# A change to a kernel

A Trainium2 kernel in raw Bass. Each change is traced through the code before it is run; then its result is given, and at the end why.

## The inputs

From the reference program:

~~~python
D_MODEL = 1024
BATCH = 1
SEQ = 256
DEPTH = 2
N_MIXERS = 2
HEAD_DIM = 64
MEM_LEN = 256
MEM_HEADS = 4
MEM_WIDTH = MEM_HEADS * HEAD_DIM
MIX_WIDTH = D_MODEL - MEM_WIDTH
CONV_WIDTH = 31
MOBA_HEADS = MIX_WIDTH // HEAD_DIM
MOBA_BLOCK = 256
MOBA_TOPK = 3
Q_CHUNK = 64
N_GROUPS = 4
EXPERTS_PER_GROUP = 8
EXPERT_TOPK = 2
D_EXPERT = 512
LN_EPS = 1e-5
DEEPNORM_ALPHA = (2 * DEPTH) ** 0.25
DEEPNORM_BETA = (8 * DEPTH) ** -0.25
N_CONV_LAYERS = (DEPTH + 1) // 2
N_MOBA_LAYERS = DEPTH // 2
ROPE_THETA = 10000.0
NORM_EPS = 1e-6
Q_BLOCK = 128
BIG = 1e9
NSA_HEADS = 8
NSA_KV_GROUPS = 2
NSA_HEADS_PER_GROUP = NSA_HEADS // NSA_KV_GROUPS
CMP_BLOCK = 32
CMP_STRIDE = 16
CMP_HIDDEN = 256
SLC_BLOCK = 64
SLC_TOPK = 16
WINDOW = 512
NSA_WIDTH = NSA_HEADS * HEAD_DIM
NSA_KV_WIDTH = NSA_KV_GROUPS * HEAD_DIM
DIFF_HEADS = 4
DIFF_QK_WIDTH = DIFF_HEADS * 2 * HEAD_DIM
DIFF_V_DIM = 2 * HEAD_DIM
DIFF_WIDTH = DIFF_HEADS * DIFF_V_DIM
SGU_CHUNK = 128
SGU_GROUPS = 4
SGU_WIDTH = 512
def setup_inputs(seed=0):
    out = dict(first_inputs(seed))
    for name, value in second_inputs(seed + 1).items():
        if name != "x":
            out[name + "_2"] = value
    return out
def setup_inputs(seed=0):
    import zlib
    import numpy as np
    out = dict(_drawn_inputs(seed))
    spreads = {}
    factors = {'conv_ln_g': 5.135,
     'conv_ln_b': 3.993,
     'b_rg': 7.473,
     'b_re': 5.455,
     'cmp_pos_k_2': 34.195,
     'cmp_pos_v_2': 3.013,
     'diff_lk1_2': 5.392,
     'diff_lk2_2': 22.432,
     'sgu_norm_2': 7.36,
     'b_merge_2': 8.0,
     'diff_subln_2': 2.715}
    for name, (base, spread) in spreads.items():
        noise = np.random.default_rng([zlib.crc32(name.encode()), seed]).standard_normal(out[name].shape)
        drawn = base * np.exp(spread * noise) if base else spread * noise
        out[name] = __import__('jax').numpy.asarray(drawn.astype(out[name].dtype))
    for name, factor in factors.items():
        out[name] = (out[name] * factor).astype(out[name].dtype)
    return out
~~~

## The kernel

This version passes the check below. Parts that the changes do not touch are left out, as marked.

~~~python
import math
import numpy as np
import concourse.bass as bass
from concourse import mybir
from collections import namedtuple
from contextlib import ExitStack
F = mybir.dt.float32
FR = mybir.dt.float32r
I32 = mybir.dt.int32
ACT = mybir.ActivationFunctionType
ALU = mybir.AluOpType
AX = mybir.AxisListType
D = 1024
T = 256
ALPHA = 4 ** 0.25
UNIT = 4096
SCALE = 64 ** -0.5
NEG = -1e30
CAP = 64
D_FF = 2816
def constants():
    c = {}
    p = np.arange(128)
    c["ident"] = np.eye(128)
    c["ones"] = np.ones((128, 128))
    c["before"] = (p[:, None] < p[None, :]).astype(float)
    c["upto"] = (p[:, None] <= p[None, :]).astype(float)
# ... lines 28 to 37 stand in the diff
    fold = np.eye(32)
    fold[30, 0:30] = 1.0
    c["fold"] = np.tile(fold, (4, 1))
    half = np.float32(10000.0) ** (-(np.arange(32, dtype=np.float32)) / np.float32(32))
    c["freq"] = half.astype(np.float32)[p % 32][:, None]
    n = np.arange(32)
    ok = np.stack([(n[None, :] < 15) & (n[None, :] * 16 + 31 <= (t * 128 + p)[:, None]) for t in range(2)], 1)
    c["rowok"] = ok[:, :, 0].astype(float)
    c["madd"] = np.where(ok, 0.0, NEG).reshape(128, 64)
    at, cols = {}, []
    k = 0
    for name, a in c.items():
        at[name] = (k, a.shape[1])
        cols.append(a.astype(np.float32))
        k += a.shape[1]
    return at, np.ascontiguousarray(np.concatenate(cols, 1))
class Paper:
    def then_inc(self, sem, by=1):
        return self
    def same(self, *a, **k):
        return self
    matmul = transpose = activation = tensor_copy = tensor_tensor = tensor_scalar = same
    scalar_tensor_tensor = reduce_max = reduce_sum = reciprocal = bn_stats = bn_aggr = same
    memset = dma_start = wait_ge = nop = same
class Seq:
    def __init__(self, done, known):
        self.done, self.known, self.names = done, known, {}
        self.n, self.e, self.seen, self.made = 0, Paper(), {}, 0
    def put(self, *key):
        self.n += 1
        self.names[key] = self.n
        return 1
    def name(self, *key):
        self.names[key] = self.n
    def at(self, *key):
        return 0 if self.known is None else self.known[key]
    def has(self, *key):
        return self.known is not None and key in self.known
    def wait_ge(self, sem, value):
        if value > self.seen.get(id(sem), 0):
            self.e.wait_ge(sem, value)
            self.seen[id(sem)] = value
    def own(self, but=0):
        self.wait_ge(self.done, self.n - but)
class Unit:
    def __init__(self, src, a, n, slot, halves=1):
        self.src, self.halves, self.slot = src, halves, slot
        self.before, slot.unit, self.freed, self.after = slot.unit, self, None, None
        self.ap = slot.ap[:, 0:a * n].rearrange("p (a n) -> p a n", a=a)
        self.parts = [slice(h * a // halves, (h + 1) * a // halves) for h in range(halves)]
        self.nth = []
        for h in range(halves):
            slot.loads[h] += 1
            self.nth.append(slot.loads[h])
class Slot:
    def __init__(self, ap, *landed):
        self.ap, self.landed, self.loads, self.unit = ap, landed, [0, 0], None
class Piece:
    def __init__(self, k, unit, ap, hi, lo, before):
        self.k, self.unit, self.ap, self.before = k, unit, ap, before
        a, n = ap.shape[1], ap.shape[2]
        self.a = a
        self.hi, self.lo = (t[:, 0:a * n].rearrange("p (a n) -> p a n", a=a) for t in (hi, lo))
class Job:
    def __init__(self, tag, q, k, causal, buf, gate=None, lam=None, heads=2):
        self.tag, self.q, self.k, self.causal, self.heads = tag, q, k, causal, heads
        self.gate, self.lam = gate, lam
        self.before, self.value, self.need, self.need_a, self.banks, self.turns = None, None, None, None, None, None
        self.P, self.PT, self.sm, self.nm, self.r4 = buf
    def keys(self, t):
        return 128 * (t + 1) if self.causal else 256
def bc_mid(a, k):
    return a.unsqueeze(1).broadcast_to([a.shape[0], k, a.shape[1]])
def bc_end(a, k):
    return a.unsqueeze(len(a.shape)).broadcast_to([*a.shape, k])
def major(w, n0, n1):
    return w.rearrange("(p c) n -> p c n", p=128)[:, :, n0:n1]
def rows(w, n0, n1):
    return w.rearrange("(c p) n -> p c n", p=128)[:, :, n0:n1]
def two(a):
# ... lines 118 to 120 left out
def program(nc, I, out):
    const_at, const_np = constants()
    with ExitStack() as ctx:
# ... lines 124 to 130 left out
        pe_done, act_done, dve_done, pool_done = (sem(x + "_done") for x in ("pe", "act", "dve", "pool"))
        cst_in, x_in, vec_in, route_in = (sem(x + "_in") for x in ("cst", "x", "vec", "route"))
        mem_in = [sem(f"mem{t}_in") for t in range(2)]
        gb_in, lam_in, gain_in, sgu_in = (sem(x + "_in") for x in ("gb", "lam", "gain", "sgu"))
# ... lines 135 to 148 left out
        GF = sb("GF", 32)[:, :].rearrange("p (l k c) -> p l k c", l=2, k=2)
        GN = sb("GN", 32)[:, :].rearrange("p (l k c) -> p l k c", l=2, k=2)
        W2 = sb("W2", 512)
        CS = sb("CS", 512)
        FLAG = sb("FLAG", 2, I32)
        NLAM = sb("NLAM", 2)[:, :]
        COS, SIN = CS[:, 0:256], CS[:, 256:512]
        ps = ctx.enter_context(nc.psum_tensor("ps", [128, 8, 512], F))
        banks = [ps[:, i, :] for i in range(8)]
        def C(name):
            k, n = const_at[name]
            return CST[:, k:k + n]
# ... lines 161 to 332 left out
        def tile(*key):
            return banks[tile_in[key]]
# ... lines 335 to 349 left out
        def a_split(pc, q):
# ... lines 351 to 354 left out
            a.e.activation(pc.hi[:, cs], pc.ap[:, cs], ACT.Copy).then_inc(act_done, a.put("hi", pc.k, q))
# ... lines 356 to 369 left out
        def p_feat(key, pc, n0, src, nk=8, bank=None, ready=None):
# ... lines 371 to 392 left out
        def a_second(dst, *key):
            a.wait_ge(pe_done, p.at(*key))
            a.e.activation(dst, tile(*key)[:, 256:512], ACT.Copy).then_inc(act_done, a.put(*key))
# ... lines 396 to 399 left out
        def p_toks(key, pc, t, src, cs=range(8), ready=None, bank=None, between=None, first=True, last=True):
# ... lines 401 to 413 left out
        def p_rows(key, pc, t, src, c0, bank=None, ready=None, first=False, last=False, cs=range(4)):
# ... lines 415 to 436 left out
        def a_transposed(tag, dst):
            for t in range(2):
                for c0 in (0, 4):
                    pv = tile(tag, t, c0).rearrange("p (c t) -> p c t", c=4)
                    a.wait_ge(pe_done, p.at(tag, t, c0))
                    a.e.activation(turned_part(dst[0], t, c0), pv, ACT.Copy).then_inc(act_done, a.put("hi", tag, t, c0))
# ... lines 443 to 504 left out
        def a_exp(j):
            for t in range(2):
                for h in range(2):
                    k = 2 * t + h
                    a.wait_ge(dve_done, v.at("max", j.tag, t))
                    if j.before:
                        a.wait_ge(pe_done, p.at("t", j.before.tag, 1))
                        a.wait_ge(dve_done, v.at("scale", j.before.tag))
                    a.e.activation(j.P[:, t, h, 0:j.keys(t)], score(j, t)[:, h, :], ACT.Exp, bias=j.nm[:, k:k + 1],
                                   scale=1.0, accum_out=j.sm[:, k:k + 1]).then_inc(act_done, a.put("s", j.tag, t))
        def v_normed(j):
# ... lines 516 to 518 left out
            v.e.reciprocal(j.r4, j.sm).then_inc(dve_done, v.put("scale", j.tag))
# ... lines 520 to 554 left out
        def a_turned(j):
            for t in range(2):
# ... lines 557 to 561 left out
                a.e.activation(j.PT[:, 0:j.heads, 0:nk, 128 * t:128 * t + 128], o,
                               ACT.Copy).then_inc(act_done, a.put("t", j.tag, t))
# ... lines 564 to 705 left out
        def act_memory():
            a.wait_ge(cst_in, 16)
            a.e.activation(EYE, C("ident"), ACT.Copy).then_inc(act_done, a.put())
            a.e.activation(UNSEEN, C("madd"), ACT.Copy).then_inc(act_done, a.put())
            a.e.activation(MASK, C("before"), ACT.Copy, scale=NEG).then_inc(act_done, a.put("mask"))
# ... lines 711 to 714 left out
            for t in range(2):
                a.wait_ge(pe_done, p.at("mv", t))
                a.e.activation(MV[:, t, :], tile("mv", t)[:, 0:256], ACT.Copy).then_inc(act_done, a.put("mv", t))
# ... lines 718 to 768 left out
        def a_head_upper(j):
            a.wait_ge(pe_done, p.at("out", j.tag))
            a.e.activation(y_part(0, j.part)[0], tile("out", j.tag)[:, 0:256], ACT.Copy).then_inc(act_done, a.put("upper", j.tag))
# ... lines 772 to 792 left out
        DWJ = DW.rearrange("p (j k) -> p j k", j=6)
# ... lines 794 to 844 left out
        def act_conv():
            def diag(n):
# ... lines 847 to 850 left out
                a.e.activation(DG[:, n % 8, :], C("ident"), ACT.Identity,
                               scale=DWJ[:, j, k:k + 1]).then_inc(act_done, a.put("tap", n))
            for s, n in enumerate(U_ORDER):
# ... lines 854 to 859 left out
                if n > 11:
                    a.wait_ge(pe_done, p.at("u", n))
                    a.e.activation(QM[0][:, n - 12, :], o, ACT.Copy, scale=SCALE).then_inc(act_done, a.put("u", n))
# ... lines 863 to 891 left out
            for t in range(2):
                ts = slice(128 * t, 128 * t + 128)
                for j in range(6):
                    a.wait_ge(dve_done, v.at("normed", j // 2, t))
                    g_, b_ = VT[:, 6 + j:7 + j], VT[:, 12 + j:13 + j]
                    a.e.activation(SIL[:, j, ts], HC[:, j, ts], ACT.Silu, bias=b_,
                                   scale=g_).then_inc(act_done, a.put("conv out", j, t))
# ... lines 899 to 1042 left out
        def act_moba():
# ... lines 1044 to 1051 left out
            for j in range(2):
                a.wait_ge(pe_done, p.at("qm", j))
                a.e.activation(QM[1][:, j, :], tile("qm", j)[:, 0:256], ACT.Copy,
                               scale=SCALE).then_inc(act_done, a.put("qm", j))
            a_next(f, 1)
            a_exp(jobs[0])
            for i in range(8):
# ... lines 1059 to 1062 left out
                if i < 6:
                    a.wait_ge(pe_done, p.at("q", i))
                    a.e.activation(MQ[:, i, :], tile("q", i)[:, 0:256], ACT.Copy, scale=SCALE).then_inc(act_done, a.put("q", i))
# ... lines 1066 to 1164 left out
        def act_raw(l, t):
# ... lines 1166 to 1173 left out
            a.e.activation(m.XP[t].rearrange("p (c d) -> p c d", c=8), x.rearrange("p (d c) -> p c d", c=8), ACT.Identity,
                           bias=small(f"shift{t}", 1), scale=s).then_inc(act_done, a.put("scaled", l, t))
            a.own()
            a.e.activation(m.X[0][:, t, :], m.XP[t], ACT.Copy).then_inc(act_done, a.put("x halves", l, t))
# ... lines 1178 to 1236 left out
        for l in range(2):
# ... lines 1238 to 1258 left out
            for name, shape in ROUTE.items():
                n = int(np.prod(shape))
# ... lines 1261 to 1292 left out
        def a_plain(dst, b, *key):
            a.wait_ge(pe_done, p.at(*key))
            a.e.activation(dst, b, ACT.Copy).then_inc(act_done, a.put(*key))
# ... lines 1296 to 1438 left out
        def act_gather(l, q):
            m = moes[l]
            for c in (2, 6):
                b = tile("xg", l, q, c).rearrange("p (k s) -> p k s", k=2)
                a.wait_ge(pe_done, p.at("xg", l, q, c))
                for k in range(2):
                    a.e.activation(m.XG[:, c + k, :], b[:, k, :], ACT.Identity, bias=GF[:, l, 1, c + k:c + k + 1],
                                   scale=GF[:, l, 0, c + k:c + k + 1]).then_inc(act_done, a.put("xg", l, q, c))
# ... lines 1447 to 1515 left out
        def act_down(l, pair):
# ... lines 1517 to 1520 left out
            for n in range(2):
                a.wait_ge(pe_done, p.at("down", l, pair, n))
                a.e.activation(m.Y[0][:, 512 * n:512 * n + 512], tile("down", l, pair, n), ACT.Identity, bias=0.0,
                               scale=weight(l, pair)).then_inc(act_done, a.put("down", l, pair, n))
# ... lines 1525 to 1629 left out
                if more:
                    dve_gather(l, pair // 2 + 1)
                dve_turn(l, pair)
                if 0 < pair < 15:
                    dve_back(l, pair - 1, 1)
                if more:
                    dve_places(l, pair // 2 + 1)
                if pair < 14:
                    dve_down(l, pair)
                if l == 0 and pair == 3:
                    dve_angles()
            some = over_flag(v, l)
            dve_down(l, 14)
            dve_back(l, 14, 0)
            dve_back(l, 14, 1)
            dve_down(l, 15, (0,))
            dve_down(l, 15, (1,))
            dve_back(l, 15, 0)
            dve_back_stats(0, 0)
            dve_back_stats(1, 0)
            dve_back(l, 15, 1)
            for t in range(2):
                dve_back_stats(t, 1)
            v.own()
            v.name("moe sum", l)
            dve_over(l, some)
            for t in range(2):
                v_layer_norm(f"ln2 {l}", t, 32 * (2 * l + 2), 2, X, dve_begin if l and t else None)
                v.name("moe out", l, t)
            v.name("end", "moe", l)
        def pool_angles():
            for l in range(2):
                if l:
                    g.wait_ge(dve_done, v.at("lam", 0))
                else:
                    g.wait_ge(pe_done, p.at("u", 2))
                for k, name in enumerate(("diff_lq1_2", "diff_lk1_2", "diff_lq2_2", "diff_lk2_2")):
                    g.e.dma_start(SIN[:, 64 * k:64 * k + 64], I[name][l].partition_broadcast(128)).then_inc(lam_in, 16)
            g.e.dma_start(COS.bitcast(I32), I["positions_2"][0].partition_broadcast(128)).then_inc(lam_in, 16)
        def dve_lam(l):
            lv = SIN.rearrange("p (k q d) -> p k q d", k=2, q=2)
            v.wait_ge(lam_in, 16 * (9 if l else 4))
            v.e.tensor_tensor(lv[:, :, 0, :], lv[:, :, 0, :], lv[:, :, 1, :], ALU.mult).then_inc(dve_done, v.put())
            v.own()
            v.e.reduce_sum(small("lam", 4)[:, 2 * l:2 * l + 2], lv[:, :, 0, :], AX.X).then_inc(dve_done, v.put("lam", l))
        def dve_angles():
            v.wait_ge(lam_in, 16 * 9)
            l4 = small("lam e", 4).rearrange("p (l k) -> p l k", k=2)
            v.wait_ge(act_done, a.at("lam"))
            v.e.tensor_tensor(NLAM, l4[:, :, 1], l4[:, :, 0], ALU.subtract).then_inc(dve_done, v.put())
            v.own()
            for l in range(2):
                v.e.tensor_scalar(NLAM[:, l:l + 1], NLAM[:, l:l + 1], -(0.8 - 0.6 * math.exp(-0.3 * l)), None,
                                  ALU.add).then_inc(dve_done, v.put())
            ang, kk = SIN, COS
            v.own()
            v.e.tensor_copy(ang, COS.bitcast(I32)).then_inc(dve_done, v.put())
            v.own()
            v.e.tensor_scalar(ang, ang, C("freq"), None, ALU.mult).then_inc(dve_done, v.put())
            v.own()
            v.e.tensor_scalar(kk, ang, 1.0 / (2 * math.pi), 12582912.0, ALU.mult, ALU.add).then_inc(dve_done, v.put())
            v.own()
            v.e.tensor_scalar(kk, kk, -12582912.0, None, ALU.add).then_inc(dve_done, v.put())
            c1 = 6.28125
            c2 = float(np.float32(np.round((2 * math.pi - c1) * 2 ** 20) / 2 ** 20))
            c3 = float(np.float32(2 * math.pi - c1 - c2))
            for c in (c1, c2, c3):
                v.own()
                v.e.scalar_tensor_tensor(ang, kk, -c, ang, ALU.mult, ALU.add).then_inc(dve_done, v.put())
            pi = float(np.nextafter(np.float32(math.pi), np.float32(0)))
            v.own()
            v.e.tensor_scalar(ang, ang, pi, -pi, ALU.min, ALU.max).then_inc(dve_done, v.put())
            v.own()
            v.e.tensor_scalar(kk, ang, math.pi / 2, -2 * math.pi, ALU.is_gt, ALU.mult).then_inc(dve_done, v.put())
            v.own()
            v.e.scalar_tensor_tensor(kk, ang, math.pi / 2, kk, ALU.add, ALU.add).then_inc(dve_done, v.put())
            v.own()
            v.e.tensor_scalar(kk, kk, pi, -pi, ALU.min, ALU.max).then_inc(dve_done, v.put("angles"))
        def act_angles():
            a.wait_ge(dve_done, v.at("lam", 1))
# ... lines 1710 to 1716 stand in the diff
        class Over:
            pass
        overs = []
        for l in range(2):
            o, m = Over(), moes[l]
            W0, W1, *_ = (x[:, :] for x in m.over)
            o.WB, o.XF = W0[:, 0:2048], W0[:, 2048:3072].rearrange("p (c s) -> p c s", c=8)
            o.Y = W0[:, 3072:4096]
            o.PQ, o.PW = W1[:, 0:128], W1[:, 128:256]
            o.G, o.GW, o.CT = (W1[:, k:k + 256].rearrange("p (t s) -> p t s", t=2) for k in (256, 512, 768))
            o.pq = o.PQ.rearrange("p (w t e) -> p w t e", w=2, t=2)
            o.flat = [x.rearrange("p (q e) -> p q e", e=32) for x in (o.PQ, o.PW)]
            o.gate, o.up, o.down = (I[w][l].rearrange("g e (p c) n -> (g e) p c n", p=128)
                                    for w in ("w_gate", "w_up", "w_down"))
            overs.append(o)
        def over_flag(s, l):
            s.wait_ge(dve_done, v.at("flag", l))
            return None if s.known is None else s.e.value_load(FLAG[0:1, l:l + 1], min_val=0, max_val=1)
        def over_ready(e, l):
            e.wait_ge(dve_done, v.at("moe sum", l))
            e.wait_ge(pe_done, p.at("back", l, 15))
            e.wait_ge(act_done, a.at("moe sum", l))
        def pe_over(l, some):
            o, m = overs[l], moes[l]
            if p.known is None:
                return
            e = p.e
            with e.If(some > 0):
                over_ready(e, l)
                for r in range(2):
                    with e.Fori(0, 32) as i:
                        step_in(p, "hotw")
                        for c in range(8):
                            for t in range(2):
                                for k in range(2):
                                    e.matmul(banks[c // 4][:, (c % 4) * 128:(c % 4) * 128 + 128],
                                             m.XC[k][:, t, c, :].bitcast(F), o.G[:, t, :], start=t == 0 and k == 0,
                                             stop=t == 1 and k == 1)
                        for t in range(2):
                            z = e.transpose(banks[2][:, t * 128:t * 128 + 128], o.GW[:, t, :], C("ident"))
                        z.then_inc(over["rows"], 1)
                        for b, x, come in ((3, "g", 0), (4, "u", 0)):
                            for hf in range(2):
                                wv = o.WB.rearrange("p (c n) -> p c n", c=4)
                                step_in(p, f"{x}{hf}in", 16)
                                for c in range(4):
                                    z = e.matmul(banks[b], o.XF[:, 4 * hf + c, :], wv[:, c, :],
                                                 start=hf == 0 and c == 0, stop=hf == 1 and c == 3)
                                z.then_inc(over[f"{x}{hf}"], 1)
                        step_in(p, "gated")
                        for c in range(4):
                            z = e.transpose(banks[5][:, c * 128:c * 128 + 128],
                                            m.H.rearrange("p (f c) -> p c f", c=4)[:, c, :], C("ident"))
                        z.then_inc(over["turn"], 1)
                        for hf in range(2):
                            wv = o.WB.rearrange("p (c n) -> p c n", c=2)
                            step_in(p, f"d{hf}in", 16)
                            for c in range(2):
                                for n in range(2):
                                    z = e.matmul(banks[6 + n], m.HT[:, 2 * hf + c, :], wv[:, c, n * 512:n * 512 + 512],
                                                 start=hf == 0 and c == 0, stop=hf == 1 and c == 1)
                            z.then_inc(over[f"d{hf}"], 1)
                        step_in(p, "y")
                        for n in range(2):
                            for t in range(2):
                                z = e.matmul(banks[2 * n + t], o.CT[:, t, :], o.Y[:, n * 512:n * 512 + 512], start=True,
                                             stop=True)
                        z.then_inc(over["back"], 1)
        def act_over(l, some):
            o, m = overs[l], moes[l]
            a.own()
            a.name("moe sum", l)
            if a.known is None:
                return
            e = a.e
            with e.If(some > 0):
                over_ready(e, l)
                for r in range(2):
                    with e.Fori(0, 32) as i:
                        wv = o.WB.rearrange("p (c n) -> p c n", c=4)
# ... lines 1797 to 1881 left out
        def v_scale(tag, t):
# ... lines 1883 to 1886 left out
            v.e.tensor_scalar(DR[:, t, :], C("ident"), r, None, ALU.mult).then_inc(dve_done, v.put("scale", tag, t))
        def p_folded(tag, t):
            sv = X[:, t, :].rearrange("p (d c) -> p c d", c=8)
            for c in range(8):
                k = c - c % 2
                b = tile(tag, k) if t or c % 2 else take((tag, k))
                p.wait_ge(dve_done, v.at("scale", tag, t))
# ... lines 1894 to 1897 left out
        def a_folded(tag, l, k):
            for c0 in range(0, 8, 2):
                a.wait_ge(pe_done, p.at(tag, c0))
                for c in (c0, c0 + 1):
                    a.e.activation(XT[0][:, c, :], tile(tag, c0)[:, 256 * (c % 2):256 * (c % 2) + 256], ACT.Identity, bias=0.0,
                                   scale=GN[:, l, k, c:c + 1]).then_inc(act_done, a.put("hi", tag, c0))
# ... lines 1904 to 1910 left out
        def act_begin():
            for t in range(2):
                a.wait_ge(dve_done, v.at("moe out", 1, t))
                a.own()
                a.e.activation(moes[1].J, X[:, t, :], ACT.Square, bias=0.0, scale=1.0,
# ... lines 1916 to 1921 left out
        def dve_begin(t):
# ... lines 1923 to 1930 left out
            v.e.tensor_scalar(DR[:, t, :], C("ident"), r, None, ALU.mult).then_inc(dve_done, v.put("scale", "begin", t))
        AREA = [B2[l][1] for l in range(2)]
        def ab(l, k, n):
            return AREA[l][:, k - 3072:k - 3072 + n]
        def pair_buffers(l, last):
            P = [ab(l, 3072 + 1024 * i, 1024).rearrange("p (t h k) -> p t h k", t=2, h=2) for i in range(2)]
            PT = [ab(l, k, 1024).rearrange("p (h k t) -> p h k t", h=2, k=2) for k in (5120, last)]
            return buffers(P, PT)
        B_OUT, B_FILL, B_ROPE = 5, 6, 7
# ... lines 1940 to 1942 left out
        for l in range(2):
            n = Nsa()
            n.QR = ab(l, 8192, 1024).rearrange("p (j t) -> p j t", j=4)
            n.QQ = ab(l, 9216, 1024).rearrange("p (j t) -> p j t", j=4)
            n.KS = ab(l, 10240, 1024).rearrange("p (g h t) -> p g h t", g=2, h=2)
            n.KW = ab(l, 11264, 1024).rearrange("p (g h t) -> p g h t", g=2, h=2)
            n.VS = ab(l, 12288, 256).rearrange("p (k d) -> p k d", k=2)
            n.VW = ab(l, 12544, 256).rearrange("p (k d) -> p k d", k=2)
            n.B = [ab(l, k, 512).rearrange("p (j m) -> p j m", j=16) for k in (3072, 3584)]
            n.HK = ab(l, 4096, 256)
            n.TR = ab(l, 4352, 512).rearrange("p (g c r n) -> p g c r n", g=2, c=2, r=4)
            n.RAW = [ab(l, 4864, 256), WORK[:, 3072:3328]]
            n.TMP2, n.GV, n.TMP = ab(l, 5120, 256), ab(l, 5632, 256), ab(l, 12800, 512)
            n.VTT = [ab(l, 5376, 256), ab(l, 5888, 256)]
            n.KC = ab(l, 6400, 128).rearrange("p (g h n) -> p g h n", g=2, h=2)
            n.VC = ab(l, 6528, 512).rearrange("p (g r d) -> p g r d", g=2, r=2)
            n.PC = ab(l, 7040, 512)
            n.PT = ab(l, 7552, 512).rearrange("p (g t) -> p g t", g=2)
            n.TK = ab(l, 8064, 60).rearrange("p (c n) -> p c n", c=2)
# ... lines 1962 to 1967 left out
            for j in range(4):
                for br, K, V in ((1, n.KS, n.VS), (2, n.KW, n.VW)):
                    job = Job(("nsa", l, j, br), n.QQ[:, j, :], K[:, j // 2], True, buf[br - 1],
# ... lines 1971 to 1982 left out
        def p_rope(key, raw, i=None):
            n = raw.shape[1]
            p.e.matmul(take(key, i)[:, 0:n], C("perm"), raw, start=True, stop=True).then_inc(pe_done, p.put(*key))
        def v_rope(key, raw, dst, tmp, *name):
            n = raw.shape[1] // 256
            def side(x):
                return x.rearrange("p (n t) -> p n t", n=n)
            v.wait_ge(pe_done, p.at(*key))
            v.own()
            v.e.tensor_tensor(side(tmp), side(tile(*key)[:, 0:256 * n]), bc_mid(SIN, n),
                              ALU.mult).then_inc(dve_done, v.put(*key))
            v.e.tensor_tensor(side(dst), side(raw), bc_mid(COS, n), ALU.mult).then_inc(dve_done, v.put())
            v.own()
            v.e.tensor_tensor(dst, dst, tmp, ALU.add).then_inc(dve_done, v.put(*name))
# ... lines 1997 to 1999 left out
        def pe_nsa(l):
# ... lines 2001 to 2003 left out
            def rope(i):
                p.wait_ge(act_done, a.at("nq", l, 2 * i + 1))
                p_rope(("nq rope", l, i), twin(n.QR, i))
            def keys_rope(k, i=None):
                p.wait_ge(act_done, a.at("keys", l, k))
                p_rope(("keys rope", l, k), n.RAW[k], i)
# ... lines 2010 to 2018 left out
            rope(0)
# ... lines 2020 to 2023 left out
            rope(1)
# ... lines 2025 to 2036 left out
            keys_rope(1, B_ROPE)
# ... lines 2038 to 2091 left out
        def pe_compressed(l):
            n = nsas[l]
            b = take(("pc", l), B_ROPE)
# ... lines 2095 to 2128 left out
        def act_nsa(l):
            n, f = nsas[l], f"in{l}"
            def query(j):
                a.wait_ge(pe_done, p.at("nq", l, j))
                a.e.activation(n.QR[:, j, :], tile("nq", l, j)[:, 0:256], ACT.Copy,
                               scale=SCALE).then_inc(act_done, a.put("nq", l, j))
            def keys(k):
                a.wait_ge(pe_done, p.at("keys", l, k))
                a.e.activation(n.RAW[k], tile("keys", l, k)[:, 0:256], ACT.Copy).then_inc(act_done, a.put("keys", l, k))
            def hidden(k):
# ... lines 2139 to 2141 left out
                a.e.activation(n.HK, tile("hidden", l, k)[:, 0:256], ACT.Copy).then_inc(act_done, a.put("hidden", l, k))
            def vals(k):
                a.wait_ge(pe_done, p.at("vals", l, k))
                a.e.activation(n.VTT[k], tile("vals", l, k)[:, 0:256], ACT.Copy).then_inc(act_done, a.put("vals", l, k))
            def vals_back(k):
                a.wait_ge(pe_done, p.at("vals back", l, k))
                a.e.activation((n.VS, n.VW)[k], tile("vals back", l, k)[:, 0:256].rearrange("p (t d) -> p t d", t=2),
                               ACT.Copy).then_inc(act_done, a.put("vals back", l, k))
# ... lines 2150 to 2162 left out
            a.e.activation(n.GV[0:24, :], tile("gates", l)[0:24, 0:256], ACT.Copy).then_inc(act_done, a.put("gates", l))
# ... lines 2164 to 2168 left out
            a.e.activation(n.GT, tile("gates back", l)[:, 0:48].rearrange("p (t n) -> p t n", t=2), ACT.Exp, bias=0.0,
                           scale=-1.0).then_inc(act_done, a.put("gates back", l))
# ... lines 2171 to 2174 left out
            for h in range(2):
                for r in range(4):
                    q0 = 32 * r
                    a.e.activation(n.VC[q0:q0 + 32, h, r // 2, (r % 2) * 64:(r % 2) * 64 + 64],
                                   tile("vc", l)[q0:q0 + 32, h * 64:h * 64 + 64],
                                   ACT.Copy).then_inc(act_done, a.put("vc", l))
# ... lines 2181 to 2202 left out
        def dve_nsa(l):
            n, f = nsas[l], f"in{l}"
            def rope(i):
                v_rope(("nq rope", l, i), twin(n.QR, i), twin(n.QQ, i), n.TMP, "queries", l, i)
# ... lines 2207 to 2214 left out
            rope(0)
            v_next(f, 3)
            rope(1)
# ... lines 2218 to 2235 left out
                    v.wait_ge(pe_done, p.at("no", l, j.j))
                    v_halves(hi, lo, tile("no", l, j.j)[:, 0:256]).then_inc(dve_done, v.put("no", l, j.j))
                elif j.j == 0:
                    v.wait_ge(pe_done, p.at("pc", l))
                    v.e.tensor_copy(n.PT, tile("pc", l).rearrange("p (g t) -> p g t", g=2)).then_inc(dve_done, v.put("pc", l))
            v_attend(n.jobs, out, lambda i: dve_diff_in(l, i), True)
        def dve_rows(l):
            n = nsas[l]
            P, b = (x.rearrange("p (h n) -> p h n", h=16) for x in (n.PC, tile("rows", l)))
            most = small("row max", 16)
            v.wait_ge(pe_done, p.at("rows", l))
            v.e.reduce_max(most, b, AX.X).then_inc(dve_done, v.put())
            v.own()
            v.e.tensor_tensor(P, b, bc_end(most, 32), ALU.subtract).then_inc(dve_done, v.put("rows", l))
            v.name("rows less", l)
        def dve_gates(l):
            n = nsas[l]
            v.wait_ge(act_done, a.at("gates back", l))
            v.e.tensor_scalar(n.GT, n.GT, 1.0, None, ALU.add).then_inc(dve_done, v.put())
            v.own()
            v.e.reciprocal(n.GT, n.GT).then_inc(dve_done, v.put())
        def dve_row_weights(l):
            n = nsas[l]
            P = n.PC.rearrange("p (h n) -> p h n", h=16)
            s = small("row sum", 16)
            v.wait_ge(act_done, a.at("rows", l))
            v.e.reduce_sum(s, P, AX.X).then_inc(dve_done, v.put())
            v.own()
            v.e.reciprocal(s, s).then_inc(dve_done, v.put())
            v.own()
            for t in range(2):
                q = s[:, 8 * t:8 * t + 8]
                v.e.scalar_tensor_tensor(q, q, C("rowok")[:, t:t + 1], n.GT[:, t, :].rearrange("p (h b) -> p h b", b=3)[:, :, 0],
                                         ALU.mult, ALU.mult).then_inc(dve_done, v.put())
            v.own()
            v.e.tensor_tensor(P, P, bc_end(s, 32), ALU.mult).then_inc(dve_done, v.put("row weights", l))
        def blocks(l, k):
            n = nsas[l]
            bv = tile("blocks", l, k)[:, 0:256].rearrange("p (n j i) -> p i j n", j=8, i=2)
            return [(n.B[k][64 * i:64 * i + 64, 8 * hf:8 * hf + 8, 15 * h:15 * h + 15],
                     bv[64 * h:64 * h + 64, i, :, hf:hf + 15]) for i in range(2) for h in range(2) for hf in range(2)]
        def dve_blocks(l, k):
            v.wait_ge(pe_done, p.at("blocks", l, k))
            for to, x in blocks(l, k):
                v.e.tensor_copy(to, x).then_inc(dve_done, v.put("blocks", l, k))
        def a_blocks(l, k):
            a.wait_ge(pe_done, p.at("blocks", l, k))
            for to, x in blocks(l, k):
                a.e.activation(to, x, ACT.Copy).then_inc(act_done, a.put("blocks", l, k))
        def dve_keys(l, k, K):
            n = nsas[l]
            v_rope(("keys rope", l, k), n.RAW[k], n.TMP2, n.TMP[:, 0:256], "keys roped", l, k)
            v.own()
            for i in range(2):
                h = 1 - i
                v.e.tensor_copy(K[64 * h:64 * h + 64, i, h, :],
                                n.TMP2[64 * i:64 * i + 64, :]).then_inc(dve_done, v.put("keys in", l, k))
        def a_keys(l, k, K):
            n = nsas[l]
            a.wait_ge(dve_done, v.at("keys roped", l, k))
            a.wait_ge(pool_done, g.at("zero nsa", l))
            for h in range(2):
                r = slice(64 * h, 64 * h + 64)
                a.e.activation(K[r, h, h, :], n.TMP2[r, :], ACT.Copy).then_inc(act_done, a.put("keys in", l, k))
        def pool_nsa(l):
            n = nsas[l]
            ended(g, *(("ffn", 0) if l else ("moe", 1)))
            g.wait_ge(pe_done, p.at(N_NORM[l], 6))
            for k in range(2):
                q = 68 + 32 * k + 16 * l
                g.e.tensor_copy(n.B[k][:, :, 30], VT[:, q:q + 16]).then_inc(pool_done, g.put())
                g.e.memset(n.B[k][:, :, 31:32], 0.0).then_inc(pool_done, g.put("blocks", l))
            for x in (n.TR, n.KC, n.KS, n.VC, n.KW, diffs[l].KP):
                g.e.memset(x, 0.0).then_inc(pool_done, g.put("zero nsa", l))
        class Diff:
            pass
        diffs = []
        for l in range(2):
            d = Diff()
            d.QQ = WORK[:, 0:1024].rearrange("p (j t) -> p j t", j=4)
# ... lines 2316 to 2321 stand in the diff
            buf = pair_buffers(l, 7168)
            d.jobs = [Job(("diff", l, j), d.QQ[:, j, :], d.KP[:, j], True, buf[j % 2], lam=NLAM[:, l:l + 1], heads=1)
                      for j in range(4)]
            for j in range(4):
                d.jobs[j].j, d.jobs[j].need = j, ("dqk in", l, 4 + j)
            chain(d.jobs, [lambda k, h, j=j, V=d.V: V[:, k, j * 128:j * 128 + 128] for j in range(4)])
# ... lines 2328 to 2337 stand in the diff
                pe_diff_values(l, 0)
        def pe_diff_values(l, k):
            for t in range(2):
                p_rows(("dv", l, t), p_piece(f"in{l}", DIFF + 4 + k), t, XT, 4 * k, B_FILL + t, first=k == 0,
                       last=k == 1)
        def act_diff_in(l, i):
            d, f = diffs[l], f"in{l}"
            if i < 8:
# ... lines 2346 to 2351 stand in the diff
            else:
                a_next(f, DIFF + 4)
        def dve_diff_in(l, i):
# ... lines 2355 to 2367 stand in the diff
                        r = slice(64 * h, 64 * h + 64)
                        v.e.tensor_tensor(d.KP[r, j, h, :], d.TMP2[r, :], d.TMP[r, :],
                                          ALU.add).then_inc(dve_done, v.put("dqk in", l, q))
            if i < 8:
                v_next(f, DIFF + i // 2, 1 + i % 2)
            else:
                v_next(f, DIFF + 4)
        def pe_diff(l):
            d = diffs[l]
            def out(j):
                b = take(("out", j.tag), B_OUT)
                p.wait_ge(dve_done, v.at("dv", l, 0))
                p.wait_ge(act_done, a.at("dv", l, 1))
                p_values(j, b, True, True).then_inc(pe_done, p.put("out", j.tag))
            p_attend(d.jobs, out, lambda i: pe_sgu_in(l, i))
            p.name("end", "diff", l)
# ... lines 2384 to 2389 stand in the diff
            def out(j):
                if j.j % 2:
                    a_plain(d.O[:, j.j, :], tile("out", j.tag)[:, 0:256], "out", j.tag)
            a_attend(d.jobs, out, lambda i: act_sgu_in(l, i))
            a.wait_ge(dve_done, v.at("out", ("diff", l, 2)))
            a.own()
            a.e.activation(d.SQ, d.O.rearrange("p j t -> p (j t)"), ACT.Square).then_inc(act_done, a.put("dsq", l))
            a.name("end", "diff", l)
        def dve_diff(l):
            d = diffs[l]
            def out(j):
                if j.j % 2 == 0:
                    v_plain(d.O[:, j.j, :], tile("out", j.tag)[:, 0:256], "out", j.tag)
            v_attend(d.jobs, out, lambda i: dve_sgu_in(l, i))
            v.name("end", "diff", l)
        class Sgu:
            pass
        sgus = []
        for l in range(2):
            s = Sgu()
            s.UT = ab(l, 9216, 1024).rearrange("p (g t) -> p g t", g=4)
            s.V = ab(l, 10240, 1024).rearrange("p (t d) -> p t d", t=2)
            s.WG = ab(l, 6144, 512).rearrange("p (g s) -> p g s", g=4)
            s.WT = ab(l, 5632, 512).rearrange("p (g t) -> p g t", g=4)
            s.BS, s.NG, s.J, s.S2 = ab(l, 6656, 512), ab(l, 11264, 512), ab(l, 7168, 512), ab(l, 5120, 512)
            sgus.append(s)
        SGU = DIFF + 6
        def pe_sgu_in(l, i):
            f = f"in{l}"
            if i == 0:
                pe_diff_values(l, 1)
            for x in range(2):
                if 0 < i < 3:
                    p_rows(("sv", l, x), p_piece(f, SGU + i - 1), x, XT, 4 * (i - 1), B_FILL + x, first=i == 1,
                           last=i == 2)
                elif i > 2:
                    p_feat(("su", l, 2 * (i - 3) + x), p_piece(f, SGU + i - 1), 128 * x, XT, bank=B_FILL + x)
        def act_sgu_in(l, i):
            s, f = sgus[l], f"in{l}"
            a_next(f, DIFF + 5 + i)
            if i == 0:
                a_plain(diffs[l].V[:, 1, :], tile("dv", l, 1), "dv", l, 1)
            elif i == 2:
                a_plain(s.V[:, 1, :], tile("sv", l, 1), "sv", l, 1)
            elif i > 2:
                j = 2 * (i - 3) + 1
                a_plain(s.UT[:, j, :], tile("su", l, j)[:, 0:256], "su", l, j)
        def dve_sgu_in(l, i):
            s, f = sgus[l], f"in{l}"
            v_next(f, DIFF + 5 + i)
            if i == 0:
                v_plain(diffs[l].V[:, 0, :], tile("dv", l, 0), "dv", l, 0)
            elif i == 2:
                v_plain(s.V[:, 0, :], tile("sv", l, 0), "sv", l, 0)
            elif i > 2:
                j = 2 * (i - 3)
                v_plain(s.UT[:, j, :], tile("su", l, j)[:, 0:256], "su", l, j)
        def pe_sgu_turned(l):
            s = sgus[l]
            b = take(("wg", l))
            p.wait_ge(sgu_in, 48 * (l + 1))
            for k in range(4):
                i = p.e.transpose(b[:, k * 128:k * 128 + 128], s.WG[:, k, :], C("ident"))
            i.then_inc(pe_done, p.put("wg", l))
        def pe_sums(l):
            d = diffs[l]
            b = take(("dsum", l))
            p.wait_ge(act_done, a.at("dsq", l))
            for k in range(8):
                i = p.e.matmul(b[:, k:k + 1], d.SQ[:, 128 * k:128 * k + 128], C("ones")[:, 0:1], start=True, stop=True)
            i.then_inc(pe_done, p.put("dsum", l))
        def pe_scales(l, k):
            d = diffs[l]
            b = take(("dscale", l, k))
            p.wait_ge(dve_done, v.at("ddiag", l))
            p.e.matmul(b, C("ones"), d.SQ[:, 512 * k:512 * k + 512], start=True,
                       stop=True).then_inc(pe_done, p.put("dscale", l, k))
        def pe_gated(l, k):
            s = sgus[l]
            b = take(("gated", l, k))
# ... lines 2470 to 2489 left out
        def act_gelu(l):
# ... lines 2491 to 2497 left out
            for t in range(2):
                a.own()
                a.e.activation(s.J, s.V[:, t, :], ACT.Square, bias=0.0, scale=1.0,
# ... lines 2501 to 2507 left out
        def dve_sgu(l):
            s, d = sgus[l], diffs[l]
# ... lines 2510 to 2521 left out
        def dve_scales(l):
            d, r = diffs[l], small("dsums", 8)
# ... lines 2524 to 2538 left out
        def dve_difference(l, k):
            d = diffs[l]
# ... lines 2541 to 2780 left out
        def act_rounded(l, c):
            w = ffns[l]
            a.wait_ge(dve_done, v.at("product", l, c))
            a.e.activation(w.H[0][:, c, :], w.FV[:, c % 2, :], ACT.Copy).then_inc(act_done, a.put("fh", l, c))
# ... lines 2785 to 2954 left out
def kernel(**inputs):
# ... lines 2956 to 2959 left out
    for name in NAMES + ["cst"]:
        a = constants()[1] if name == "cst" else np.ascontiguousarray(inputs[name])
# ... lines 2962 to 2967 left out
~~~

## The check

Each version is built for the chip and then run in the instruction-level simulator with its race detector on. The run must end, and the outputs must be finite and agree with the reference within bounds. A version can fail by a data race, a semaphore race, a deadlock, NaN or inf, wrong values, a read of memory that it has not written, or a refusal by the build. The simulator fills memory that was never written with NaN and refuses most reads of bytes that still belong to an earlier tile.

## Change 1, to the kernel above

~~~diff
--- before.py
+++ after.py
@@ -28,10 +28,11 @@
     perm = np.zeros((128, 128))
     for m in range(128):
         if m % 64 < 32:
-            perm[m + 32, m] = -1.0
+            perm[m + 32, m] = 1.0
         else:
             perm[m - 32, m] = 1.0
     c["perm"] = perm
+    c["sign"] = np.where(p % 64 < 32, -1.0, 1.0)[:, None]
     c["iota"] = np.tile(np.arange(128), (128, 1))
     c["rev4"] = np.tile(np.arange(4, 0, -1), (128, 1))
     c["rev8"] = np.tile(np.arange(8, 0, -1), (128, 1))
@@ -1710,7 +1711,7 @@
             a.e.activation(small("lam e", 4), small("lam", 4), ACT.Exp).then_inc(act_done, a.put("lam"))
             a.wait_ge(dve_done, v.at("angles"))
             a.e.activation(COS, COS, ACT.Sin).then_inc(act_done, a.put())
-            a.e.activation(SIN, SIN, ACT.Sin).then_inc(act_done, a.put("angles"))
+            a.e.activation(SIN, SIN, ACT.Sin, scale=C("sign")).then_inc(act_done, a.put("angles"))
         def step_in(s, name, by=1):
             s.e.wait_ge(over[name], by)
             s.e.sem_clear(over[name])
@@ -2316,6 +2317,7 @@
             d.KP = WORK[:, 1024:3072].rearrange("p (j h t) -> p j h t", j=4, h=2)
             d.V = WORK[:, 3072:4096].rearrange("p (k d) -> p k d", k=2)
             d.RAW = [ab(l, 8192, 256), ab(l, 8448, 256)]
+            d.SWAP = [ab(l, 6144, 256), ab(l, 7040, 256)]
             d.TMP, d.TMP2 = ab(l, 8704, 256), ab(l, 8960, 256)
             d.O = ab(l, 12800, 1024).rearrange("p (j t) -> p j t", j=4)
             d.SQ, d.R = ab(l, 8192, 1024), WORK[:, 0:1024]
@@ -2328,10 +2330,7 @@
             diffs.append(d)
         DIFF = 6
         def pe_diff_in(l, i):
-            d, f = diffs[l], f"in{l}"
-            if i:
-                p.wait_ge(act_done, a.at("dqk", l, i - 1))
-                p_rope(("dqk rope", l, i - 1), d.RAW[(i - 1) % 2], B_ROPE)
+            f = f"in{l}"
             if i < 8:
                 p_feat(("dqk", l, i), p_piece(f, DIFF + i // 2), (i % 2) * 128, XT, bank=B_FILL)
             else:
@@ -2346,6 +2345,12 @@
                 a.wait_ge(pe_done, p.at("dqk", l, i))
                 if i > 1:
                     a.wait_ge(dve_done, v.at("dqk in", l, i - 2))
+                if i == 1:
+                    a.wait_ge(pe_done, p.at("pc", l))
+                for q in range(0, 128, 32):
+                    r = q ^ 32
+                    a.e.activation(d.SWAP[i % 2][q:q + 32, :], tile("dqk", l, i)[r:r + 32, 0:256], ACT.Copy,
+                                   scale=1.0 if i > 3 else SCALE).then_inc(act_done, a.put())
                 a.e.activation(d.RAW[i % 2], tile("dqk", l, i)[:, 0:256], ACT.Copy,
                                scale=1.0 if i > 3 else SCALE).then_inc(act_done, a.put("dqk", l, i))
                 a_next(f, DIFF + i // 2, 1 + i % 2)
@@ -2355,13 +2360,14 @@
             d, f = diffs[l], f"in{l}"
             if i:
                 q, j = i - 1, (i - 1) % 4
+                v.wait_ge(act_done, a.at("dqk", l, q))
+                v.own()
+                v.e.tensor_tensor(d.TMP, d.SWAP[q % 2], SIN, ALU.mult).then_inc(dve_done, v.put())
                 if q < 4:
-                    v_rope(("dqk rope", l, q), d.RAW[q % 2], d.QQ[:, j, :], d.TMP, "dqk in", l, q)
+                    v.e.tensor_tensor(d.QQ[:, j, :], d.RAW[q % 2], COS, ALU.mult).then_inc(dve_done, v.put())
+                    v.own()
+                    v.e.tensor_tensor(d.QQ[:, j, :], d.QQ[:, j, :], d.TMP, ALU.add).then_inc(dve_done, v.put("dqk in", l, q))
                 else:
-                    v.wait_ge(pe_done, p.at("dqk rope", l, q))
-                    v.own()
-                    v.e.tensor_tensor(d.TMP, tile("dqk rope", l, q)[:, 0:256], SIN,
-                                      ALU.mult).then_inc(dve_done, v.put("dqk rope", l, q))
                     v.e.tensor_tensor(d.TMP2, d.RAW[q % 2], COS, ALU.mult).then_inc(dve_done, v.put())
                     v.own()
                     for h in range(2):
@@ -2384,6 +2390,7 @@
         def act_diff(l):
             d, s = diffs[l], sgus[l]
             a.wait_ge(pe_done, p.at("no", l, 3))
+            a.wait_ge(dve_done, v.at("dqk in", l, 7))
             a.e.dma_start(s.WG, I["sgu_w_2"][l].rearrange("g t s -> t g s")).then_inc(sgu_in, 16)
             a.e.dma_start(s.BS, I["sgu_b_2"][l].rearrange("g t -> (g t)").partition_broadcast(128)).then_inc(sgu_in, 16)
             a.e.dma_start(s.NG, I["sgu_norm_2"][l].partition_broadcast(128)).then_inc(sgu_in, 16)
~~~

### Trace

1. The hunks in order.
- `constants()`: both halves of `perm` are now +1. A new column `c["sign"]`, shape (128, 1), is placed after `perm`, so later offsets move by one.
- `act_angles`: `SIN` is made with `scale=C("sign")`.
- `Diff`: `SWAP` at area words 6144..6400 and 7040..7296.
- `pe_diff_in`: the wait on `("dqk", l, i - 1)` and the `dqk rope` matmul into `B_ROPE` (bank 7) go.
- `act_diff_in`: four 32-partition copies from bank 6 into `SWAP[i % 2]`, plus a wait on `("pc", l)` at i = 1.
- `dve_diff_in`: `TMP = SWAP * SIN`. The wait moves from PE to ScalarE.
- `act_diff`: a wait on `("dqk in", l, 7)` before three DMAs.

2. Is the sign algebra kept? Output row m of the `perm` matmul was `-raw[m+32]` for m % 64 < 32 and `raw[m-32]` otherwise, times sin. It is now `raw[m+32]` and `raw[m-32]`, and `sign` is -1 exactly on p % 64 < 32. Since sin(-x) = -sin(x), the product is equal. `v_rope` multiplies by `bc_mid(SIN, n)` on the same partitions, so the NSA query and key ropes stay right. `COS` is made without the sign. The clamp `ALU.min, ALU.max` to ±pi is symmetric, so a negated angle remains in range.

3. Is the scale operand legal and written? `C("sign")` is a `[128, 1]` SBUF slice. The Trainium skill's page "ScalarE: Activation LUTs" gives scale as an immediate or a `[128,1]` per-partition operand, computed as `func(scale * in + bias)`. `act_memory` has `a.wait_ge(cst_in, 16)` long before, on this queue. Offsets come from `at[name]`, built by the same loop. The allocation of `CST` is in left-out lines. Growth is 4 bytes per partition.

4. Copies by hand, with `r = q ^ 32`. q = 0 reads 32..64, q = 32 reads 0..32, q = 64 reads 96..128, and q = 96 reads 64..96. Thus `SWAP[m] = raw[m ^ 32]`, the unsigned permutation. Scale matches `RAW`: `SCALE` for i = 0..3 and 1.0 for 4..7. Each access begins on a quadrant and spans 32 partitions. Input and output begin at different partitions, a form ScalarE already carries out in `a_blocks` (64*h to 64*i). The source is PSUM and the target fp32 SBUF, both reachable by ScalarE. Shapes are [32, 256] on each side.

5. Can PE overwrite bank 6 before all five reads end? `RAW` is the last reader and carries the name `("dqk", l, i)`. The four copies raise `act_done` before it, through `a.put()`. ScalarE is strict FIFO by the skill's queue account, and the named count includes the copies. The `take` body is left out, but its release name `dqk` is still issued last.

6. Reuse between trips. At i = 0 and 1 there is no earlier swap reader. At i = 4, `a.wait_ge(dve_done, v.at("dqk in", l, 2))` precedes the write of `SWAP[0]`; DVE read it for q = 2, then `v.own()`, then issued `dqk in` 2. At i = 7 the same holds with 5. On DVE, `v.wait_ge(act_done, a.at("dqk", l, q))` covers both `SWAP` and `RAW`, since the copies count below it. The removed PE wait ordered only the rope tile.

7. DVE arithmetic. For q = 0, `TMP` is written, then `QQ = RAW * COS`, `v.own()`, then the add. The first `v.own()` also holds the overwrite of `TMP` behind the previous trip's add. For q = 4..7 `TMP2` is written and both operands are complete before the `KP` adds. `SIN` and `COS` were already consumed by the NSA ropes on this engine.

8. Does `SWAP[0]`, 6144..6400, hit live NSA data? Printed tenants: `VTT[1]` ends at 5888 + 256 = 6144, `KC` begins at 6400, and the pair buffer at 5120 has 1024 words, ending at 6144. The range lies between them. `n.GT` and the NSA value of `last` are in left-out lines, so no further claim is possible there.

9. Does `SWAP[1]`, 7040..7296, hit live data? `VC` is 6528..7040 and just misses. `PC` is 7040..7552 and overlaps. `PC` is written by the row steps and read by PE for tile `("pc", l)`, which is copied into `n.PT` at 7552. `if i == 1: a.wait_ge(pe_done, p.at("pc", l))` puts the first write behind that reader, and transitively behind the row writers. Later odd trips follow it in order. The printed NSA lines show no `PC` read after `pc`.

10. Could that wait close a cycle? PE would have to need a ScalarE event after i = 1 before issuing `pc`. The tile's input is `row weights`, which needs ScalarE `rows`. DVE consumes `pc` at job `j.j == 0`. The call sites of `pe_compressed` and the attend loops are left out, so their exact places stay open; the printed dependencies form no cycle.

11. Later tenants of the swap words. `WG` 6144..6656 covers `SWAP[0]`; `BS` 6656..7168 covers part of `SWAP[1]`. The DMAs now follow `a.wait_ge(dve_done, v.at("dqk in", l, 7))`, after the last DVE reads of both. Diff `PT[1]` at 7168 overlaps 7168..7296. Its ScalarE writer in `a_turned` for the diff jobs is issued after the same wait. `dve_diff_in(l, 8)` needs only `dqk` 7, issued in `act_diff_in(l, 7)` before `act_diff`, so the new wait has a producer that does not depend on it.

12. The removed PE block. Its wait on `dqk` i - 1 protected `RAW` for PE, which no longer reads it. Bank 7's next use is `("dv", l, 1)` through `B_FILL + t`, after `pc`, whose DVE reader issues `("pc", l)`. No printed line still asks for `dqk rope`. Fewer waits on `pe_done` on DVE leave its `seen` for that semaphore lower, so later `wait_ge` calls on it are emitted and not skipped.

13. Weighing. No step led to a failure. The riskiest new access is the write of `SWAP[1]` over `PC`, closed by the wait on `("pc", l)`; next are the `WG` and `BS` loads over the swap words, closed by the wait on `dqk in` 7. Residual risk is an unseen tenant of 6144..6400 or an unseen place of `pc` that makes the wait circular. The forecast is a pass.

Verdict before the run: it passes the check (chance of passing: 82 in 100).

### Result

The version passed the check. It also gave the right result on a Trainium2 chip.

## Why change 1 passed

A near version failed with a data race:

~~~text
RaceCondition: Single-core race (core 0)
WRITE(AB0) without proper synchronization with prior op READ(AB0) which is DVE instruction #1038, but this WRITE is only synchronized with DVE instructions through #1037. The current op is SDMA packets on HWDGE queue of Activation (qActDynamicHW) engines 0,1,2,3,4,5,6,7,8,9,10,11,12,13,14,15 (#10 on engine 0).
Prior Instruction I-16549 : DVE TensorTensor wait:S[dve_done]>=1029 out=[dt.float32@AB0_set+5632:[[10752, 128], [1, 256]]] in=[dt.float32@AB0_set+3968:[[10752, 128], [1, 256]], dt.float32@CS_set+256:[[512, 128], [1, 256]]] op=AluOpType.mult  update:S[dve_done]++1
[cut]
~~~

From that version to this one:

~~~diff
--- before.py
+++ after.py
@@ -2391,4 +2391,5 @@
             d, s = diffs[l], sgus[l]
             a.wait_ge(pe_done, p.at("no", l, 3))
+            a.wait_ge(dve_done, v.at("dqk in", l, 7))
             a.e.dma_start(s.WG, I["sgu_w_2"][l].rearrange("g t s -> t g s")).then_inc(sgu_in, 16)
             a.e.dma_start(s.BS, I["sgu_b_2"][l].rearrange("g t -> (g t)").partition_broadcast(128)).then_inc(sgu_in, 16)
~~~

The change could most easily have broken where the `d.SWAP` words are reused. `d.SWAP[1]` is `ab(l, 7040, 256)`, and `s.BS` is `ab(l, 6656, 512)`, words 6656 to 7168. They share 128 words per partition. `s.WG`, 6144 to 6656, covers all of `d.SWAP[0]`.

`a.wait_ge(dve_done, v.at("dqk in", l, 7))` keeps this right. The named add comes after the last DVE reads of both swap buffers, and the three loads are issued after the wait. The Trainium skill's DMA page says that DMA engines do not wait on semaphores; the issuing sequencer must wait first.

The near version lacks only that line. Its message names a DVE read of `AB0_set+3968`, and 7040 - 3072 = 3968, so the operand is `d.SWAP[1]`. The output at +5632 is `d.TMP` (8704 - 3072). The write is on the Activation DMA queue and is ordered only through DVE #1037, one short of reader #1038. The message does not name the DMA; among the three loads in `act_diff`, only `s.BS` overlaps that read. The reader is likely the q = 7 product. The near version on a chip: not run.

Before the change, `d.SWAP` and its reads did not exist, so the loads had no such reader to wait for. The code's overlap and its missing order decide the case.

The trace in hindsight. Step 11 decided it: it found `BS` over part of `SWAP[1]` and the wait that closes it.

Step 6 is false in "The removed PE wait ordered only the rope tile": PE had itself waited on `dqk`, so that wait also ordered DVE's read of `RAW`. The new ScalarE wait replaces this.

Step 11 is false in "needs only `dqk` 7": `v.own()` also waits for earlier DVE instructions.

Step 5 rested on the left-out `take` body; steps 8 and 10 left `n.GT`, `last` and the attend loops open. The pass shows no race and no deadlock there in the simulated run. The chip's right result is separate evidence.

To carry over. When an operand is moved into words that a later DMA load will overwrite, compare the word ranges and check that the issuing queue waits for the operand's last reader, not merely for an earlier phase.
